# A change to a kernel

A Trainium2 kernel in Tile for eight cores. Each change is traced through the code before it is run; then its result is given, and at the end why.

## The inputs

From the reference program:

~~~python
D_MODEL = 2048
BATCH = 1
SEQ = 256
DEPTH = 1
N_HEADS = 16
N_KV_HEADS = 4
HEAD_DIM = D_MODEL // N_HEADS
GROUP = N_HEADS // N_KV_HEADS
Q_BLOCK = 128
ROPE_THETA = 10000.0
AXIS_DIM = HEAD_DIM // 2
GRID_W = 64
CONV_WIDTH = D_MODEL // 2
CONV_KERNEL = 31
D_FF = 4 * D_MODEL
PLE_DIM = 256
N_BRANCHES = 2
EPS = 1e-6
Q_W = N_HEADS * HEAD_DIM
KV_W = N_KV_HEADS * HEAD_DIM
IN_W = 2 * CONV_WIDTH + Q_W + 2 * KV_W + N_BRANCHES * D_MODEL
kernel_name = "hybrid_conformer_gqa_axial_gated_encoder_block"
_drawn_inputs = setup_float32
def setup_float32(seed: int = 0) -> dict:
    key = jax.random.key(0)
    ks = jax.random.split(key, 24)
    f32 = jnp.float32
    def nrm(k, shape, scale):
        return jax.random.normal(k, shape, f32) * scale
    def gain(k, shape):
        return 1.0 + 0.02 * jax.random.normal(k, shape, f32)
    return {
        "x": nrm(ks[0], (BATCH, SEQ, D_MODEL), 1.0),
        "p": nrm(ks[1], (DEPTH, BATCH, SEQ, PLE_DIM), 1.0),
        "norm_mix": gain(ks[2], (DEPTH, D_MODEL)),
        "w_in": nrm(ks[3], (DEPTH, D_MODEL, IN_W), D_MODEL ** -0.5),
        "w_dw": nrm(ks[4], (DEPTH, CONV_KERNEL, CONV_WIDTH), CONV_KERNEL ** -0.5),
        "conv_ln_g": gain(ks[5], (DEPTH, CONV_WIDTH)),
        "conv_ln_b": nrm(ks[6], (DEPTH, CONV_WIDTH), 0.02),
        "w_conv_proj": nrm(ks[7], (DEPTH, CONV_WIDTH, D_MODEL), CONV_WIDTH ** -0.5),
        "q_norm": gain(ks[8], (DEPTH, HEAD_DIM)),
        "k_norm": gain(ks[9], (DEPTH, HEAD_DIM)),
        "w_attn_proj": nrm(ks[10], (DEPTH, Q_W, D_MODEL), Q_W ** -0.5),
        "w_out": nrm(ks[11], (DEPTH, D_MODEL, D_MODEL), D_MODEL ** -0.5),
        "norm_ffn": gain(ks[12], (DEPTH, D_MODEL)),
        "w_ff1": nrm(ks[13], (DEPTH, D_MODEL, D_FF), D_MODEL ** -0.5),
        "w_ff2": nrm(ks[14], (DEPTH, D_FF, D_MODEL), D_FF ** -0.5),
        "norm_ple": gain(ks[15], (DEPTH, D_MODEL)),
        "w_ple_gate": nrm(ks[16], (DEPTH, D_MODEL, D_MODEL), D_MODEL ** -0.5),
        "w_ple_proj": nrm(ks[17], (DEPTH, PLE_DIM, D_MODEL), PLE_DIM ** -0.5),
        "norm_final": gain(ks[18], (D_MODEL,)),
    }
def setup_float32(seed=0):
    import zlib
    import numpy as np
    out = dict(_drawn_inputs(seed))
    spreads = {}
    factors = {'norm_mix': 7.076,
     'conv_ln_g': 28.752,
     'conv_ln_b': 29.118,
     'q_norm': 8.0,
     'k_norm': 8.0,
     'norm_ffn': 9.369,
     'norm_ple': 200.0,
     'norm_final': 22.427,
     'p': 8.0,
     'w_ple_gate': 8.0,
     'w_ple_proj': 8.0}
    for name, (base, spread) in spreads.items():
        noise = np.random.default_rng([zlib.crc32(name.encode()), seed]).standard_normal(out[name].shape)
        drawn = base * np.exp(spread * noise) if base else spread * noise
        out[name] = __import__('jax').numpy.asarray(drawn.astype(out[name].dtype))
    for name, factor in factors.items():
        out[name] = (out[name] * factor).astype(out[name].dtype)
    return out
def setup_inputs():
    return {k: jnp.asarray(v).astype(jnp.bfloat16) for k, v in setup_float32(0).items()}
~~~

## The kernel

This version passes the check below. Parts that the changes do not touch are left out, as marked.

~~~python
import contextlib
import numpy as np
import concourse.bass as bass
from concourse import mybir
from concourse.kernels.custom_comms.operand import DstId, remote_transfer
from concourse.libnrt import PhysicalAddress, get_dma_mask_from_physical, logical_to_physical_core_id
P = 128
S = 256
D = 2048
KT = D // P
NT = 31
POOL_TAPS = (0, 1, 2)
PE_TAPS = range(3, 31)
EPS = 1e-6
BF = mybir.dt.bfloat16
F16 = mybir.dt.float16
F32 = mybir.dt.float32
FR = mybir.dt.float32r
ALU = mybir.AluOpType
AF = mybir.ActivationFunctionType
AX = mybir.AxisListType.X
ENG = mybir.EngineType
GROUPS = [list(range(8))]
G3S = 2.0 ** -8
KO = list(range(0, KT, 2)) + list(range(1, KT, 2))
def input_shard_spec():
    c = ("core_a", "core_b", "hbm")
    return {
        "w_dw": (None, None, c),
        "conv_ln_g": (None, c),
        "conv_ln_b": (None, c),
# ... lines 32 to 42 left out
def _rope_tables():
    pos = np.arange(S)
    inv = 10000.0 ** (-np.arange(0, 64, 2, dtype=np.float64) / 64)
    row = (pos // 64)[:, None] * inv[None, :]
    col = (pos % 64)[:, None] * inv[None, :]
    cos = np.concatenate([np.cos(row), np.cos(row), np.cos(col), np.cos(col)], 1)
    sin = np.concatenate([-np.sin(row), np.sin(row), -np.sin(col), np.sin(col)], 1)
    t = np.stack([cos, sin], 1).astype(np.float16)
    return t.reshape(2, P, 2, P).transpose(1, 2, 0, 3).reshape(P, 512).copy()
def kernel(tc, ins, outs):
    nc = tc.nc
# ... lines 54 to 63 left out
    ):
        early = es.enter_context(tc.sbuf_pool(name="early", bufs=1))
        cur = [sb]
        def T(shape, dt, name, tag=None):
            return cur[0].tile(shape, dt, name=name, tag=tag or name)
        def E(shape, dt, name, tag=None):
            return early.tile(shape, dt, name=name, tag=tag or name)
        def bank(name):
            return pz.tile([P, 512], F32, name=name, tag="z")
        def tbank(name, dt=F32):
            return pt.tile([P, 512 if dt == F32 else 1024], dt, name=name, tag="t")
        paced = []
        def wload(dst, src, lag=4, after=None):
            i = nc.sync.dma_start(out=dst, in_=src)
            if len(paced) >= lag:
                tc.add_manual_dep(i.ins, paced[-lag].ins.name, sync_dep, reason="pace")
            if after is not None:
                tc.add_manual_dep(i.ins, after.ins.name, sync_dep, reason="behind an exchange")
            paced.append(i)
        pending = []
        def issue(n, after=None, lag=4):
            for _ in range(min(n, len(pending))):
                dst, src = pending.pop(0)
                wload(dst, src, lag, after)
                after = None
        mm = nc.tensor.matmul
        V = nc.vector
        A = nc.scalar
        G = nc.gpsimd
        x_sb = [E([P, D], BF, f"x{b}") for b in range(2)]
        wqkv = E([P, KT, 384], BF, "wqkv")
        rt = E([P, 2, 2, 2, P], F32, "rt")
        wcab = E([P, KT, 256], BF, "wcab")
        diag = E([P, NT, P], BF, "diag")
        cst_mine = T([P, 4], F32, "cst_mine")
        cst_all = T([P, 8, 4], F32, "cst_all")
        def two(shape, dt, name):
            return [T(shape, dt, f"{name}_{b}") for b in range(2)]
        kv_mine = E([P, 2, P], F16, "kv_mine")
        kv_all = E([P, 2, 2, P], F16, "kv_all")
        ab_mine = E([P, 2, S], F16, "ab_mine")
        ab_all = E([P, 2, S], F16, "ab_all")
        y_mine, y_all = two([P, P], F16, "y_mine"), two([P, 8, P], F16, "y_all")
        o_mine, o_all = two([P, 2, P], F16, "o_mine"), two([P, 8, 2, P], F16, "o_all")
        def four(shape, dt, name):
            return [two(shape, dt, f"{name}{b}") for b in range(2)]
        m_mine, m_all = four([P, P], F16, "m_mine"), four([P, 8, P], F16, "m_all")
        h2_mine, h2_all = four([P, P], F16, "h2_mine"), four([P, 8, P], F16, "h2_all")
        s2_mine, s2_all = two([P, 1], F32, "s2_mine"), two([P, 8, 1], F32, "s2_all")
        rs_all = [two([P, 8, P], F16, f"rs_all{b}") for b in range(2)]
        h3_mine = [two([P, P], F16, f"h3_mine{b}") for b in range(2)]
        h3_all = [two([P, 8, P], F16, f"h3_all{b}") for b in range(2)]
        s3_mine, s3_all = two([P, 2], F32, "s3_mine"), two([P, 8, 2], F32, "s3_all")
        x3_mine, x3_all = two([P, 2, P], BF, "x3_mine"), two([P, 8, 2, P], BF, "x3_all")
        s4_mine, s4_all = two([P, 2], F32, "s4_mine"), two([P, 8, 2], F32, "s4_all")
        shared = [cst_all, kv_all, ab_all, *y_all, *o_all, *sum(m_all, []), *sum(h2_all, []), *s2_all, *rs_all[0], *rs_all[1], *h3_all[0], *h3_all[1], *s3_all, *x3_all, *s4_all]
        rowg = E([16, P], BF, "rowg")
        roww = E([NT, P], BF, "roww")
        rows = E([6, P], BF, "rows")
        tab = E([P, 2, 2, P], F16, "tab")
        gq = E([P, 2, P], BF, "gq")
        gfin = T([P, 256], BF, "gfin")
        xo_sb = E([P, 2, 256], BF, "xo_sb")
        wg = E([P, KT, 512], BF, "wg")
        idf = T([P, P], F32, "idf")
        idb = T([P, P], BF, "idb")
        idh = T([P, P], F16, "idh")
        w_in = ins["w_in"][0].rearrange("(k p) n -> p k n", p=P)
        def win(dst, col, n, k0, k1):
            wload(dst, w_in[:, k0:k1, bass.ds(col, n)])
        def load(name, kt, n, step, order=None):
            src = ins[name][0].rearrange("(k p) n -> p k n", p=P)
            n1 = min(n, 1024)
            tiles = [T([P, step, n], BF, f"{name}_{i}") for i in range(kt // step)]
            for i in order or range(kt // step):
                for c in range(0, n, n1):
                    pending.append((tiles[i][:, :, c:c + n1], src[:, i * step:(i + 1) * step, c:c + n1]))
            return lambda k: tiles[k // step][:, k % step, :]
        def loads():
            nc.sync.dma_start(out=rowg[:], in_=ins["norm_mix"][0].rearrange("(k p) -> k p", p=P))
            for c in range(2):
                for b, q in ((0, A), (1, nc.sync)):
                    q.dma_start(out=x_sb[b][:, c * 1024:c * 1024 + 1024], in_=ins["x"][0, b * P:(b + 1) * P, c * 1024:c * 1024 + 1024])
            G.memset(idf[:], 0.0)
            G.affine_select(out=idf[:], in_=idf[:], compare_op=ALU.not_equal, fill=1.0, base=0,
                            pattern=[[-1, P]], channel_multiplier=1)
            G.dma_start(out=roww[:], in_=ins["w_dw"][0])
            G.dma_start(out=rows[0:1, :], in_=ins["conv_ln_g"][:, :])
            G.dma_start(out=rows[1:2, :], in_=ins["conv_ln_b"][:, :])
            G.dma_start(out=rows[2:4, :], in_=ins["norm_ffn"][0].rearrange("(k p) -> k p", p=P))
            G.dma_start(out=rows[4:6, :], in_=ins["norm_ple"][0].rearrange("(k p) -> k p", p=P))
            for c in range(4):
                win(wqkv[:, c * 4:c * 4 + 4, 0:256], pid * 256 + 2048, 256, c * 4, c * 4 + 4)
            for c in range(4):
                win(wcab[:, c * 4:c * 4 + 4, :], pid % 2 * 1024 + pid // 2 * 256, 256, c * 4, c * 4 + 4)
            for c in range(2):
                win(wqkv[:, c * 8:c * 8 + 8, 256:384], pid % 4 // 2 * 512 + pid // 4 * 256 + pid % 2 * 128 + 4096, 128, c * 8, c * 8 + 8)
            nc.sync.dma_start(out=tab[:].rearrange("p a b c -> p (a b c)"), in_=tab_d[:, :])
            nc.sync.dma_start(out=gq[:, 0, :], in_=ins["q_norm"][0].partition_broadcast(P))
            nc.sync.dma_start(out=gq[:, 1, :], in_=ins["k_norm"][0].partition_broadcast(P))
            for w in range(2):
                for c in range(4):
                    pending.append((wg[:, c * 4:c * 4 + 4, w * 256:w * 256 + 256], w_in[:, c * 4:c * 4 + 4, bass.ds(pid * 256 + 5120 + 2048 * w, 256)]))
            wcp = load("w_conv_proj", 8, 256, 4)
            return load("w_attn_proj", KT, 256, 4), wcp, load("w_out", KT, 256, 4)
        ones = T([P, P], F32, "ones")
        onesr = T([P, P], FR, "onesr")
        mhalf = T([P, 4], F32, "mhalf")
        def rsq(ap, n):
            G.tensor_tensor(out=ap, in0=ap, in1=mhalf[:, 0:n], op=ALU.pow)
# ... lines 174 to 176 left out
        ):
            sems = list(cc.sems)
            statj = T([P, 16], F32, "statj")
            def mean_eps(dst, src, n, scale, eps):
                V.tensor_scalar(out=statj[:, 0:n], in0=src, scalar1=scale, scalar2=eps, op0=ALU.mult, op1=ALU.add, accum_out=dst)
            def gather(dst, src, pat="R p n t -> S p R n t", **kw):
                s = sems.pop(0)
                kw = kw or dict(repeat=pat)
                inc = cc.remote_dma_broadcast_einops(dst[:], src[:], remote_sem=s, **kw)
                cc.wait_inc(s, inc, acquire=[dst[:]])
            def to_peers(dst, plan):
                s = sems.pop(0)
                for arm in tc.SwitchCoreId([ENG.Pool], n=256):
                    rank = arm.logical % 8
                    sends = []
                    for src, to, r, engines in plan(rank):
                        phys = logical_to_physical_core_id(arm.logical - rank + r, arm.node_id_4, trn_type="TRN2")
                        assert engines & ~get_dma_mask_from_physical(arm.pa.phys, phys) == 0
                        pa = PhysicalAddress.from_phys(phys)
                        sends.append(remote_transfer(dst_ids=[DstId(rid=pa.rid, pnc=pa.pnc)], dma_engine_mask=engines, remote_sem=s.sem, src=src, dst=to))
                    cc.remote_dma_fused(sends)
                cc.wait_inc(s, 16, acquire=[dst])
            wap, wcp, wout = loads()
            issue(1)
            wz = E([P, S], BF, "wz")
            V.memset(wz[:], 0.0)
            zw = bank("ps_warm")
            def warm(n):
                for _ in range(n):
                    mm(zw[:, 0:S], lhsT=wz[:, 0:P], rhs=wz[:], start=True, stop=True)
            warm(8)
            V.memset(ones[:], 1.0)
            V.memset(mhalf[:], -0.5)
            V.tensor_copy(onesr[:], ones[:])
            act0 = E([P, 1], F32, "act0")
            A.activation(out=act0[:], in_=ones[:, 0:1], func=AF.Tanh)
            pid_j = E([P, 1], F32, "pid_j")
            V.tensor_copy(pid_j[:], ones[:, bass.ds(pid_v, 1)])
            V.tensor_copy(idb[:], idf[:])
            V.tensor_copy(idh[:], idf[:])
            u_pad = E([P, S + NT - 1], F16, "u_pad")
            V.memset(u_pad[:], 0.0)
            cols = T([P, 64], F32, "cols")
            ps = tbank("ps_cols", BF)
            nc.tensor.transpose(ps[:, 0:16], rowg[:], idb[0:16, 0:16])
            V.tensor_copy(cols[:, 0:16], ps[:, 0:16])
            g_mix = cols[:, 0:16]
            hT = E([P, KT, S], F16, "hT")
            warm(4)
            def x_group(b, q, on_act):
                ps = pz.tile([P, 1024], BF, name="ps_x", tag="z")
                for j in range(4):
                    k = q * 4 + j
                    nc.tensor.transpose(ps[:, j * P:(j + 1) * P], x_sb[b][:, k * P:(k + 1) * P], idb[:])
                if not on_act:
                    V.tensor_tensor(
                        out=hT[:, q * 4:(q + 1) * 4, b * P:(b + 1) * P],
                        in0=ps[:, 0:512].rearrange("p (k t) -> p k t", k=4),
                        in1=g_mix[:, q * 4:(q + 1) * 4].unsqueeze(2).to_broadcast([P, 4, P]),
                        op=ALU.mult)
                else:
                    for j in range(4):
                        k = q * 4 + j
                        A.activation(out=hT[:, k, b * P:(b + 1) * P], in_=ps[:, j * P:(j + 1) * P], func=AF.Copy, scale=g_mix[:, k:k + 1])
            for q, b, on_act in ((0, 0, 0), (1, 0, 1), (0, 1, 0), (1, 1, 1), (2, 0, 0), (3, 0, 1), (2, 1, 0), (3, 1, 0)):
                x_group(b, q, on_act)
            ps = tbank("ps_cols2", BF)
            nc.tensor.transpose(ps[:, 0:NT], roww[:], idb[0:NT, 0:NT])
            wdw = T([P, NT], F32, "wdw")
            V.tensor_scalar(out=wdw[:], in0=ps[:, 0:NT], scalar1=0.5, scalar2=None, op0=ALU.mult)
            rx = T([P, 2], F32, "rx")
            rx2 = T([P, 2], F32, "rx2")
            junkx = E([P, D], BF, "junkx")
            for b in range(2):
                A.activation(out=junkx[:], in_=x_sb[b][:], func=AF.Square, accum_out=rx[:, b:b + 1])
            def diags(t0, t1):
                for t in range(t0, t1):
                    V.tensor_scalar(out=diag[:, t, :], in0=idb[:], scalar1=wdw[:, t:t + 1], scalar2=None, op0=ALU.mult)
            diags(3, 24)
            V.tensor_scalar(out=rx[:], in0=rx[:], scalar1=1.0 / D, scalar2=EPS, op0=ALU.mult, op1=ALU.add)
            rsq(rx[:], 2)
            diags(24, 31)
            V.tensor_tensor(out=rx2[:], in0=rx[:], in1=rx[:], op=ALU.mult)
            V.tensor_scalar(out=rx2[:], in0=rx2[:], scalar1=1.0 / P, scalar2=None, op0=ALU.mult)
            dg = E([P, 4, P], FR, "dg")
            for b in range(2):
                V.tensor_scalar(out=dg[:, b, :], in0=idf[:], scalar1=rx[:, b:b + 1], scalar2=None, op0=ALU.mult)
            gsw = E([P, 2, P], F32, "gsw")
            g4 = gq[:].rearrange("p h (a t j) -> p (h a) t j", a=2, t=2)
            gs4 = gsw[:].rearrange("p h (a t j) -> p (h a) t j", a=2, t=2)
            def rope_table(eng, w):
                for t in range(2):
                    eng.tensor_copy(gs4[:, w * 2:w * 2 + 2, t, :], g4[:, w * 2:w * 2 + 2, 1 - t, :])
                eng.tensor_tensor(out=rt[:, w, 0, :, :], in0=tab[:, 0, :, :], in1=gq[:, w, :].unsqueeze(1).to_broadcast([P, 2, P]), op=ALU.mult)
                eng.tensor_tensor(out=rt[:, w, 1, :, :], in0=tab[:, 1, :, :], in1=gsw[:, w, :].unsqueeze(1).to_broadcast([P, 2, P]), op=ALU.mult)
            zq = bank("ps_q")
            for c in range(4):
                for b in range(2):
                    for k in range(c * 4, c * 4 + 4):
                        mm(zq[:, b * 256:b * 256 + 256], lhsT=hT[:, k, b * P:(b + 1) * P], rhs=wqkv[:, k, 0:256], start=(k == 0 and b == 0), stop=(k == KT - 1 and b == 1))
            psc = [bank("ps_c") for n in range(2)]
            def cab(k0, k1):
                for n in range(2):
                    for k in range(k0, k1):
                        mm(psc[n][:, 0:S], lhsT=wcab[:, k, n * P:(n + 1) * P], rhs=hT[:, k, :], start=(k == 0), stop=(k == KT - 1))
            for c in range(3):
                cab(c * 4, c * 4 + 4)
            prx = tbank("ps_rx")
            mm(prx[:, 0:S], lhsT=onesr[:], rhs=dg[:, 0:2, :].rearrange("p a t -> p (a t)"), start=True, stop=True)
            cab(12, KT)
            ps3 = tbank("ps_cols3", BF)
            nc.tensor.transpose(ps3[:, 0:6], rows[:], idb[0:6, 0:6])
            R = E([P, S], F32, "R")
            qT = E([P, 2, S], F16, "qT")
            kT = E([P, S], F16, "kT")
            junk = E([P, P], BF, "junk")
            t1 = E([P, 2, 2, P], F32, "t1")
            t2 = E([P, 2, 2, P], F32, "t2")
            def swapped(b, dst, z, w, nh):
                r = rt[:, w, 1, b, :].rearrange("p (a t j) -> p a t j", a=2, t=2)
                zz = z.rearrange("p h (a t j) -> p h a t j", a=2, t=2)
                dd = dst.rearrange("p h (a t j) -> p h a t j", a=2, t=2)
                for u in range(2):
                    if nh == 1:
                        V.tensor_tensor(out=dd[:, 0, :, u, :], in0=zz[:, 0, :, 1 - u, :], in1=r[:, :, u, :], op=ALU.mult)
                    else:
                        V.tensor_tensor(out=dd[:, :, :, u, :], in0=zz[:, :, :, 1 - u, :], in1=r[:, :, u, :].unsqueeze(1).to_broadcast([P, 2, 2, 32]), op=ALU.mult)
            zq3 = zq[:].rearrange("p (b h d) -> p b h d", b=2, h=2)
            sq = E([P, 2, 2], F32, "sq")
            qn = E([P, 2, 2, P], F16, "qn")
            tb = E([P, S], F32, "tb")
            for b in range(2):
                for h in range(2):
                    A.activation(out=junk[:], in_=zq3[:, b, h, :], func=AF.Square, accum_out=sq[:, b, h:h + 1])
            A.copy(R[:], prx[:, 0:S])
            V.tensor_tensor(out=sq[:], in0=sq[:], in1=rx2[:].unsqueeze(2).to_broadcast([P, 2, 2]), op=ALU.mult)
            V.tensor_scalar(out=sq[:], in0=sq[:], scalar1=EPS, scalar2=None, op0=ALU.add)
            rsq(sq[:].rearrange("p b h -> p (b h)"), 4)
            zk = bank("ps_k")
            for c in range(2):
                for b in range(2):
                    for k in range(c * 8, c * 8 + 8):
                        mm(zk[:, b * P:(b + 1) * P], lhsT=hT[:, k, b * P:(b + 1) * P], rhs=wqkv[:, k, 256:384], start=(k == 0 and b == 0), stop=(k == KT - 1 and b == 1))
            for b in range(2):
                V.tensor_copy(xo_sb[:, b, :], x_sb[b][:, bass.ds(pid_v * 256, 256)])
            for n in range(2):
                iab = V.tensor_tensor(out=ab_mine[:, n, :], in0=psc[n][:, 0:S], in1=R[:], op=ALU.mult)
            def ab_plan(rank):
                to = ab_all[:, rank % 2, :]
                return [(ab_mine[:, n, :], to, rank // 2 * 2 + n, (0x00FF, 0xFF00)[n]) for n in range(2)]
            to_peers(ab_all[:], ab_plan)
            issue(2, after=iab)
            V.tensor_tensor(out=sq[:], in0=sq[:], in1=rx[:].unsqueeze(2).to_broadcast([P, 2, 2]), op=ALU.mult)
            V.tensor_copy(cols[:, 47:53], ps3[:, 0:6])
            rope_table(V, 0)
            A.activation(out=tb[:], in_=ab_all[:, 1, :], func=AF.Tanh, scale=0.5)
            V.scalar_tensor_tensor(out=u_pad[:, 15:15 + S], in0=tb[:], scalar=1.0, in1=ab_all[:, 0, :], op0=ALU.add, op1=ALU.mult)
            for b in range(2):
                ikv = A.activation(out=kv_mine[:, b, :], in_=zk[:, b * P:(b + 1) * P], func=AF.Copy, scale=rx[:, b:b + 1])
            rope_table(G, 1)
            def kv_plan(rank):
                first = rank // 4 * 4 + rank % 2 * 2
                to = kv_all[:, rank % 4 // 2, :, :]
                return [(kv_mine[:], to, first, 0x00FF), (kv_mine[:], to, first + 1, 0xFF00)]
            to_peers(kv_all[:], kv_plan)
            issue(14, after=ikv)
            kx, vt = kv_all[:, 0, :, :], kv_all[:, 1, :, :]
            acc = [E([P, S], F32, f"acc{i}") for i in range(len(POOL_TAPS))]
            sk = E([P, 2], F32, "sk")
            kn = E([P, 2, P], F16, "kn")
            kt1 = E([P, 2, P], F32, "kt1")
            kt2 = E([P, 2, P], F32, "kt2")
            cu = E([P, 2, S], FR, "cu")
            pcv = bank("ps_conv")
            tg = T([P, 2, 2, S], F16, "tg")
            gt = E([P, 2, S], F32, "gt")
            psg = [bank("ps_g")]
            def gate_mm(w, n, k0=0, k1=KT):
                for k in range(k0, k1):
                    mm(psg[w][:, n * S:(n + 1) * S], lhsT=wg[:, k, w * 256 + n * P:w * 256 + (n + 1) * P], rhs=hT[:, k, :], start=(k == 0), stop=(k == KT - 1))
            def gate_ew(w):
                V.tensor_tensor(out=gt[:], in0=psg[w][:].rearrange("p (n t) -> p n t", n=2), in1=R[:].unsqueeze(1).to_broadcast([P, 2, S]), op=ALU.mult)
                A.activation(out=tg[:, w, :, :], in_=gt[:], func=AF.Tanh, scale=0.5)
            gate_mm(0, 0, 0, 4)
            def conv(taps):
                for t in taps:
                    mm(pcv[:, 0:S], lhsT=diag[:, t, :], rhs=u_pad[:, t:t + S], start=(t == PE_TAPS[0]), stop=(t == PE_TAPS[-1]))
            conv(PE_TAPS[:-2])
            for i, t in enumerate(POOL_TAPS):
                A.activation(out=acc[i][:], in_=u_pad[:, t:t + S], func=AF.Copy, scale=wdw[:, t:t + 1])
            for i in range(1, len(POOL_TAPS)):
                G.tensor_tensor(out=acc[0][:], in0=acc[0][:], in1=acc[i][:], op=ALU.add)
            V.tensor_tensor(out=t1[:], in0=zq3, in1=rt[:, 0, 0, :, :].unsqueeze(2).to_broadcast([P, 2, 2, P]), op=ALU.mult)
            for b in range(2):
                swapped(b, t2[:, b, :, :], zq3[:, b, :, :], 0, 2)
            V.tensor_tensor(out=t1[:], in0=t1[:], in1=t2[:], op=ALU.add)
            for b in range(2):
                A.activation(out=junk[:], in_=kx[:, b, :], func=AF.Square, accum_out=sk[:, b:b + 1])
            for b in range(2):
                for h in range(2):
                    A.activation(out=qn[:, b, h, :], in_=t1[:, b, h, :], func=AF.Copy, scale=sq[:, b, h:h + 1])
            V.tensor_tensor(out=kt1[:], in0=kx, in1=rt[:, 1, 0, :, :], op=ALU.mult)
            V.tensor_scalar(out=sk[:], in0=sk[:], scalar1=1.0 / P, scalar2=EPS, op0=ALU.mult, op1=ALU.add)
            rsq(sk[:], 2)
            for b in range(2):
                swapped(b, kt2[:, b:b + 1, :], kx[:, b:b + 1, :], 1, 1)
            V.tensor_tensor(out=kt1[:], in0=kt1[:], in1=kt2[:], op=ALU.add)
            for b in range(2):
                V.tensor_scalar(out=kn[:, b, :], in0=kt1[:, b, :], scalar1=sk[:, b:b + 1], scalar2=None, op0=ALU.mult)
            psq = tbank("ps_qT", F16)
            for h in range(2):
                for b in range(2):
                    nc.tensor.transpose(psq[:, (h * 2 + b) * P:(h * 2 + b + 1) * P], qn[:, b, h, :], idh[:])
            conv(PE_TAPS[-2:])
            gate_mm(0, 0, 4, 5)
            psk = tbank("ps_kT", F16)
            for b in range(2):
                nc.tensor.transpose(psk[:, b * P:(b + 1) * P], kn[:, b, :], idh[:])
            V.tensor_tensor(out=cu[:, 0, :], in0=pcv[:, 0:S], in1=acc[0][:], op=ALU.add)
            V.tensor_copy(kT[:], psk[:, 0:S])
            A.copy(qT[:], psq[:, 0:512].rearrange("p (h t) -> p h t", h=2))
            A.activation(out=cu[:, 1, :], in_=cu[:, 0, :], func=AF.Square)
            gate_mm(0, 0, 5, 9)
            pst = pcv[:, S:S + 8]
            def cst_mms(w):
                for b in range(2):
                    c = (b * 2 + w) * 2
                    mm(pst[:, c:c + 2], lhsT=cu[:, w, b * P:(b + 1) * P], rhs=onesr[:, 0:2], start=True, stop=True)
            cst_mms(0)
            scale = float(P) ** -0.5
            mx = E([P, 2, 2], F32, "mx")
            pe = [E([P, 2, S], F16, f"pe{b}") for b in range(2)]
            l = [E([P, 2], F32, f"l{b}") for b in range(2)]
            dl = E([P, 2, 2, P], F16, "dl")
            pss = [bank("ps_s") for b in range(2)]
            def scores(b):
                for h in range(2):
                    mm(pss[b][:, h * S:(h + 1) * S], lhsT=qT[:, h, b * P:(b + 1) * P], rhs=kT[:], start=True, stop=True)
            def softmax(b):
                V.tensor_reduce(out=mx[:, b, :], in_=pss[b][:].rearrange("p (h s) -> p h s", h=2), axis=AX, op=ALU.max)
                V.tensor_scalar(out=mx[:, b, :], in0=mx[:, b, :], scalar1=-scale, scalar2=None, op0=ALU.mult)
                for h in range(2):
                    A.activation(out=pe[b][:, h, :], in_=pss[b][:, h * S:(h + 1) * S], func=AF.Exp, bias=mx[:, b, h:h + 1], scale=scale, accum_out=l[b][:, h:h + 1])
            def inverse(b):
                V.reciprocal(l[b][:], l[b][:])
                for h in range(2):
                    V.tensor_scalar(out=dl[:, b, h, :], in0=idh[:], scalar1=l[b][:, h:h + 1], scalar2=None, op0=ALU.mult)
            scores(0)
            cst_mms(1)
            scores(1)
            gate_mm(0, 0, 9, 10)
            V.tensor_copy(cst_mine[:], pst[:, 0:8].rearrange("p (c o) -> p c o", o=2)[:, :, 0])
            gather(cst_all, cst_mine, "R p f -> S p R f")
            softmax(0)
            softmax(1)
            st = E([P, 4], F32, "st")
            V.tensor_reduce(out=st[:], in_=cst_all[:].rearrange("p r f -> p f r"), axis=AX, op=ALU.add)
            V.tensor_scalar(out=st[:], in0=st[:], scalar1=1.0 / 1024, scalar2=None, op0=ALU.mult)
            st3 = st[:].rearrange("p (b w) -> p b w", w=2)
# ... lines 436 to 438 left out
            V.tensor_tensor(out=lr3[:, 0, :], in0=st3[:, :, 1], in1=lr3[:, 1, :], op=ALU.subtract)
            V.tensor_scalar(out=lr3[:, 0, :], in0=lr3[:, 0, :], scalar1=0.0, scalar2=EPS, op0=ALU.max, op1=ALU.add)
            rsq(lr[:, 0:2], 2)
            inverse(0)
            inverse(1)
            def dg_part(w):
                V.tensor_tensor(out=dg[:, w * 2:w * 2 + 2, :], in0=idf[:].unsqueeze(1).to_broadcast([P, 2, P]), in1=lr3[:, w, :].unsqueeze(2).to_broadcast([P, 2, P]), op=ALU.mult)
            dg_part(0)
            V.tensor_tensor(out=lr3[:, 1, :], in0=st3[:, :, 0], in1=lr3[:, 0, :], op=ALU.mult)
# ... lines 448 to 453 left out
            for o, a, f in ((g_ple, cols[:, 51:53], G3S), (g_ple256, cols[:, 51:53], G3S * 256), (g_ffnh, g_ffn, 0.5), (lnh, cols[:, 47:49], 0.5)):
                V.tensor_scalar(out=o[:], in0=a, scalar1=f, scalar2=None, op0=ALU.mult)
            pT = E([P, 2, 2, S], F16, "pT")
            def turn_p(kb):
                ps = tbank("ps_pT")
                for b in range(2):
                    for h in range(2):
                        c = h * 2 + b
                        mm(ps[:, c * P:(c + 1) * P], lhsT=pe[b][:, h, kb * P:(kb + 1) * P], rhs=dl[:, b, h, :], start=True, stop=True)
                src = ps[:].rearrange("p (h t) -> p h t", h=2)
                A.copy(pT[:, kb, :, :], src)
            gate_mm(0, 0, 10, KT)
            gate_mm(0, 1)
            psg.append(bank("ps_g"))
            gate_mm(1, 0, 0, 5)
            for kb in range(2):
                turn_p(kb)
            gate_mm(1, 0, 5, 8)
            pb = bank("ps_bst")
            mm(pb[:], lhsT=onesr[:], rhs=dg[:].rearrange("p a t -> p (a t)"), start=True, stop=True)
            gate_mm(1, 0, 8, 14)
            yl = E([P, S], F32, "yl")
            th = E([P, S], F32, "th")
            yg = E([P, S], F32, "yg")
            V.tensor_tensor(out=yl[:], in0=cu[:, 0, :], in1=pb[:, 0:S], op=ALU.mult)
            V.tensor_tensor(out=yl[:], in0=yl[:], in1=pb[:, S:2 * S], op=ALU.subtract)
            A.activation(out=th[:], in_=yl[:], func=AF.Tanh, scale=lnh[:, 0:1], bias=lnh[:, 1:2])
            G.tensor_scalar(out=yg[:], in0=yl[:], scalar1=lnh[:, 0:1], scalar2=lnh[:, 1:2], op0=ALU.mult, op1=ALU.add)
            po = bank("ps_o")
            for h in range(2):
                for kb in range(2):
                    mm(po[:, h * S:(h + 1) * S], lhsT=vt[:, kb, :], rhs=pT[:, kb, h, :], start=(kb == 0), stop=(kb == 1))
            po4 = po[:].rearrange("p (h t) -> p h t", h=2)
            io = [A.copy(o_mine[b][:], po4[:, :, b * P:(b + 1) * P]) for b in range(2)]
            iy = [V.scalar_tensor_tensor(out=y_mine[b][:], in0=th[:, b * P:(b + 1) * P], scalar=1.0, in1=yg[:, b * P:(b + 1) * P], op0=ALU.add, op1=ALU.mult) for b in range(2)]
            gather(y_all[0], y_mine[0], "R p t -> S p R t")
            gather(o_all[0], o_mine[0])
            gather(y_all[1], y_mine[1], "R p t -> S p R t")
            gather(o_all[1], o_mine[1])
            xo = T([P, 2, S], F32, "xo")
            ps = tbank("ps_xo", BF)
            for b in range(2):
                for n in range(2):
                    nc.tensor.transpose(ps[:, n * S + b * P:n * S + (b + 1) * P], xo_sb[:, b, n * P:(n + 1) * P], idb[:])
            A.copy(xo[:], ps[:, 0:512].rearrange("p (n t) -> p n t", n=2))
            gate_ew(0)
            gate_mm(1, 0, 14, KT)
            gate_mm(1, 1)
            xog = T([P, 2, S], F32, "xog")
            for n in range(2):
# ... lines 504 to 507 left out
            cur[0] = late
            wff1 = load("w_ff1", KT, 1024, 1, KO)
            p_sb = T([P, 2, 256], BF, "p_sb")
            wff2 = load("w_ff2", 8, 2048, 1)
            pending.append((p_sb[:], ins["p"][0, 0].rearrange("(b p) c -> p b c", p=P)))
            wple = load("w_ple_proj", 2, 256, 2)
            pending.append((gfin[:], ins["norm_final"][:].partition_broadcast(P)))
            wgate = load("w_ple_gate", KT, 256, 4)
            issue(2, after=iy[1])
            x1 = [T([P, 2, P], F32, f"x1_{b}") for b in range(2)]
            mt = T([P, 4, P], F32, "mt", "fr0")
            for b in range(2):
                tok = slice(b * P, (b + 1) * P)
                pc = bank("ps_mc")
                for n in range(2):
                    for k in range(8):
                        mm(pc[:, n * P:(n + 1) * P], lhsT=wcp(k)[:, n * P:(n + 1) * P], rhs=y_all[b][:, k, :], start=(k == 0), stop=(k == 7))
                V.scalar_tensor_tensor(out=mt[:, b * 2:b * 2 + 2, :], in0=tg[:, 0, :, tok], scalar=1.0, in1=pc[:, 0:256].rearrange("p (n t) -> p n t", n=2), op0=ALU.add, op1=ALU.mult)
                for n in range(2):
                    pm = bank("ps_m")
                    for k in range(KT):
                        mm(pm[:, 0:P], lhsT=wap(k)[:, n * P:(n + 1) * P], rhs=o_all[b][:, k // 2, k % 2, :], start=(k == 0), stop=(k == KT - 1))
                    ma = T([P, P], F32, "ma")
# ... lines 531 to 557 left out
            def ff1_part(b, n0, n1, k0, k1, kouter):
                ks = KO[k0:k1]
                it = [(n, k) for k in ks for n in range(n0, n1)] if kouter else [(n, k) for n in range(n0, n1) for k in ks]
                for n, k in it:
                    mm(pf1[b][n // 4][:, n % 4 * P:(n % 4 + 1) * P], lhsT=wff1(k)[:, n * P:(n + 1) * P], rhs=h2_all[b][k % 2][:, k // 2, :], start=(k == 0 and n % 4 == 0), stop=(k == KT - 1 and n % 4 == 3))
            def ff1_out(b, q):
                fr = T([P, 4, P], F32, "fr", f"fr{q}")
                V.scalar_tensor_tensor(out=fr[:], in0=pf1[b][q][:].rearrange("p (n t) -> p n t", n=4), scalar=0.0,
                                       in1=R2[b][:].unsqueeze(1).to_broadcast([P, 4, P]), op0=ALU.max, op1=ALU.mult)
                A.activation(out=fT[b][:, q * 4:(q + 1) * 4, :], in_=fr[:], func=AF.Square, scale=1.0 / 16)
            def s2(b):
                pst = tbank("ps_s2")
                mm(pst[:, 0:1], lhsT=x1s[b][:, 0, :], rhs=ones[:, 0:1], start=True, stop=True)
                V.tensor_copy(s2_mine[b][:], pst[:, 0:1])
                gather(s2_all[b], s2_mine[b], "R p f -> S p R f")
            def s2_post(b):
                mean_eps(r2[:, b:b + 1], s2_all[b][:].rearrange("p r o -> p (r o)"), 8, 1.0 / D, EPS)
# ... lines 575 to 606 left out
            def ff2(b, n, q):
                pf = bank("ps_f2")
                for j in range(2):
                    c = (q * 2 + j) * 2 + n
                    for k in range(8):
                        mm(pf[:, j * P:(j + 1) * P], lhsT=wff2(k)[:, c * P:(c + 1) * P], rhs=fT[b][:, k, :], start=(k == 0), stop=(k == 7))
                src = pf[:, 0:256].rearrange("p (s t) -> p s t", s=2)
                A.copy(rs_mine[b][n][:, q * 2:(q + 1) * 2, :], src)
            def rs_send(b, n):
                gather(rs_all[b][n], rs_mine[b][n], rearrange="R p S t -> S p R t")
            pleh = T([P, 2, 256], F32, "pleh")
            ppT = T([P, 2, S], BF, "ppT")
            def ple_turn():
                ps = tbank("ps_ppT", BF)
                for b in range(2):
                    for j in range(2):
                        nc.tensor.transpose(ps[:, j * S + b * P:j * S + (b + 1) * P], p_sb[:, b, j * P:(j + 1) * P], idb[:])
                A.copy(ppT[:], ps[:, 0:512].rearrange("p (n t) -> p n t", n=2))
            def ple():
                psl = tbank("ps_ple")
                for b in range(2):
                    for j in range(2):
                        mm(psl[:, b * 256:(b + 1) * 256], lhsT=ppT[:, j, b * P:(b + 1) * P], rhs=wple(j), start=(j == 0), stop=(j == 1))
                A.activation(out=pleh[:], in_=psl[:].rearrange("p (b n) -> p b n", b=2), func=AF.Copy, scale=0.5)
# ... lines 631 to 648 left out
            def reduce_x2(b, n):
                pxs = T([P, P], F32, f"pxs{(b + n) % 2}")
                V.tensor_reduce(out=pxs[:], in_=rs_all[b][n][:].rearrange("p r t -> p t r"), axis=AX, op=ALU.add)
                V.scalar_tensor_tensor(out=h3_mine[b][n][:], in0=pxs[:], scalar=g_ple256[:, n:n + 1], in1=x1g[b][:, n, :], op0=ALU.mult, op1=ALU.add)
                gather(h3_all[b][n], h3_mine[b][n], "R p t -> S p R t")
                x2c[b, n] = T([P, P], F32, f"x2c{b}{n}")
                V.scalar_tensor_tensor(out=x2c[b, n][:], in0=pxs[:], scalar=256.0, in1=x1[b][:, n, :], op0=ALU.mult, op1=ALU.add)
            def turn_x2(b, n):
                cs = slice(n * P, (n + 1) * P)
                pxt = tbank("ps_x2t")
                nc.tensor.transpose(pxt[:, 0:P], x2c[b, n][:], idf[:])
                A.copy(x2t[b][:, cs], pxt[:, 0:P])
                A.activation(out=junk3[:, cs], in_=pxt[:, 0:P], func=AF.Square, accum_out=s3_mine[b][:, n:n + 1])
# ... lines 662 to 673 left out
            def s3_send(b):
                gather(s3_all[b], s3_mine[b], "R p f -> S p R f")
            r3 = [T([P, 1], F32, f"r3{b}") for b in range(2)]
            th3 = [T([P, 256], F32, f"th3{b}") for b in range(2)]
            def stat3(b):
                mean_eps(r3[b][:], s3_all[b][:].rearrange("p r o -> p (r o)"), 16, 4 * G3S * G3S / D, 4 * G3S * G3S * EPS)
                rsq(r3[b][:], 1)
            pgs = {}
            def gate_mms(b, n, hs=(0, 1)):
                if n == 0:
                    pgs[b] = [bank("ps_gate") for h in range(2)]
                for h in hs:
                    for r in range(8):
                        mm(pgs[b][h][:, 0:P], lhsT=h3_all[b][n][:, r, :], rhs=wgate(r * 2 + n)[:, h * P:(h + 1) * P], start=(n == 0 and r == 0), stop=(n == 1 and r == 7))
            def gate_tanh(b, h):
                A.activation(out=th3[b][:, h * P:(h + 1) * P], in_=pgs[b][h][:, 0:P], func=AF.Tanh, scale=r3[b][:])
            x3 = [T([P, P], F32, f"x3{h}") for h in range(2)]
            def x3_cs(h):
                return slice(h * P, (h + 1) * P)
            def x3_mul(b, h):
                V.scalar_tensor_tensor(out=x3[h][:], in0=th3[b][:, x3_cs(h)], scalar=1.0, in1=pleh[:, b, x3_cs(h)], op0=ALU.add, op1=ALU.mult)
            def x3_add(b, h):
                V.tensor_tensor(out=x3[h][:], in0=x3[h][:], in1=x2t[b][:, x3_cs(h)], op=ALU.add)
            def x3_square(b, h):
                A.activation(out=junk3[:, x3_cs(h)], in_=x3[h][:], func=AF.Square, accum_out=s4_mine[b][:, h:h + 1])
            def x3_gain(b, h):
                V.tensor_tensor(out=x3_mine[b][:, h, :], in0=x3[h][:], in1=gfin[:, h * P:(h + 1) * P], op=ALU.mult)
            def x3_send(b, h):
                gather(x3_all[b][:, :, h, :], x3_mine[b][:, h, :], "R p f -> S p R f")
            def s4_send(b):
                gather(s4_all[b], s4_mine[b], "R p f -> S p R f")
            r4 = T([P, 2], F32, "r4")
            def stat4(b):
                r = r4[:, b:b + 1]
                mean_eps(r, s4_all[b][:].rearrange("p r o -> p (r o)"), 16, 1.0 / D, EPS)
                rsq(r, 1)
            ot = [T([P, D], BF, f"ot{b}") for b in range(2)]
            def final(b, c0, c1, on_act):
                r = r4[:, b:b + 1]
                src = x3_all[b][:].rearrange("p r h f -> p (r h f)")[:, c0:c1]
                if on_act:
                    A.activation(out=ot[b][:, c0:c1], in_=src, func=AF.Copy, scale=r)
                else:
                    V.tensor_scalar(out=ot[b][:, c0:c1], in0=src, scalar1=r, scalar2=None, op0=ALU.mult)
                nc.sync.dma_start(out=out[0, b * P:(b + 1) * P, c0:c1], in_=ot[b][:, c0:c1])
# ... lines 719 to 780 left out
~~~

## The check

Each version is built for the chip and then run in the instruction-level simulator with its race detector on. The run must end, and the outputs must be finite and agree with the reference within bounds. A version can fail by a data race, a semaphore race, a deadlock, NaN or inf, wrong values, a read of memory that it has not written, or a refusal by the build. The simulator fills memory that was never written with NaN and refuses most reads of bytes that still belong to an earlier tile. Tile gives a tile its slot at its first write; tiles of one tag take their slots in the order in which the code first writes them, while other ready work may be reordered; a deadlock over slots is found when the kernel is built. The race detector takes semaphore waits and drains, with what follows from them, as order. Queue order serves between TensorE's matmuls and transposes, except in the row-tile case below; on another engine it does not order a compute instruction's write after an earlier compute instruction's read, whatever the distance. It also counts as data races, when nothing orders them, two engines on one PSUM bank and 32-partition quadrant, reads included; two matmuls from different row tiles of one tiling mode into one bank and quadrant; and two Pool instructions in which different Q7 cores both read or both write the same 16 partitions, the cores being counted from each operand's start partition. A wait on an engine's compute instruction covers its earlier compute instructions. Most reads of SBUF or PSUM bytes last written under another tensor's name are refused, padding included.

## Change 1, to the kernel above

~~~diff
--- before.py
+++ after.py
@@ -9,8 +9,7 @@
 D = 2048
 KT = D // P
 NT = 31
-POOL_TAPS = (0, 1, 2)
-PE_TAPS = range(3, 31)
+NSH = 17
 EPS = 1e-6
 BF = mybir.dt.bfloat16
 F16 = mybir.dt.float16
@@ -94,7 +93,7 @@
         wqkv = E([P, KT, 384], BF, "wqkv")
         rt = E([P, 2, 2, 2, P], F32, "rt")
         wcab = E([P, KT, 256], BF, "wcab")
-        diag = E([P, NT, P], BF, "diag")
+        diag = E([P, 2, NSH, P], BF, "diag")
         cst_mine = T([P, 4], F32, "cst_mine")
         cst_all = T([P, 8, 4], F32, "cst_all")
         def two(shape, dt, name):
@@ -102,7 +101,7 @@
         kv_mine = E([P, 2, P], F16, "kv_mine")
         kv_all = E([P, 2, 2, P], F16, "kv_all")
         ab_mine = E([P, 2, S], F16, "ab_mine")
-        ab_all = E([P, 2, S], F16, "ab_all")
+        ab_all = E([P, 2, 2, P], F16, "ab_all")
         y_mine, y_all = two([P, P], F16, "y_mine"), two([P, 8, P], F16, "y_all")
         o_mine, o_all = two([P, 2, P], F16, "o_mine"), two([P, 8, 2, P], F16, "o_all")
         def four(shape, dt, name):
@@ -118,7 +117,7 @@
         s4_mine, s4_all = two([P, 2], F32, "s4_mine"), two([P, 8, 2], F32, "s4_all")
         shared = [cst_all, kv_all, ab_all, *y_all, *o_all, *sum(m_all, []), *sum(h2_all, []), *s2_all, *rs_all[0], *rs_all[1], *h3_all[0], *h3_all[1], *s3_all, *x3_all, *s4_all]
         rowg = E([16, P], BF, "rowg")
-        roww = E([NT, P], BF, "roww")
+        roww = E([2 * NSH, 2, 2, 64], BF, "roww")
         rows = E([6, P], BF, "rows")
         tab = E([P, 2, 2, P], F16, "tab")
         gq = E([P, 2, P], BF, "gq")
@@ -147,7 +146,8 @@
             G.memset(idf[:], 0.0)
             G.affine_select(out=idf[:], in_=idf[:], compare_op=ALU.not_equal, fill=1.0, base=0,
                             pattern=[[-1, P]], channel_multiplier=1)
-            G.dma_start(out=roww[:], in_=ins["w_dw"][0])
+            for q in range(2):
+                G.dma_start(out=roww[2 - q:2 - q + NT, :, q, :], in_=ins["w_dw"][0].rearrange("t (g c) -> t g c", g=2))
             G.dma_start(out=rows[0:1, :], in_=ins["conv_ln_g"][:, :])
             G.dma_start(out=rows[1:2, :], in_=ins["conv_ln_b"][:, :])
             G.dma_start(out=rows[2:4, :], in_=ins["norm_ffn"][0].rearrange("(k p) -> k p", p=P))
@@ -196,6 +196,7 @@
                         sends.append(remote_transfer(dst_ids=[DstId(rid=pa.rid, pnc=pa.pnc)], dma_engine_mask=engines, remote_sem=s.sem, src=src, dst=to))
                     cc.remote_dma_fused(sends)
                 cc.wait_inc(s, 16, acquire=[dst])
+            V.memset(roww[:], 0.0)
             wap, wcp, wout = loads()
             issue(1)
             wz = E([P, S], BF, "wz")
@@ -214,7 +215,7 @@
             V.tensor_copy(pid_j[:], ones[:, bass.ds(pid_v, 1)])
             V.tensor_copy(idb[:], idf[:])
             V.tensor_copy(idh[:], idf[:])
-            u_pad = E([P, S + NT - 1], F16, "u_pad")
+            u_pad = E([P, 2, P + NSH - 1], F16, "u_pad")
             V.memset(u_pad[:], 0.0)
             cols = T([P, 64], F32, "cols")
             ps = tbank("ps_cols", BF)
@@ -241,21 +242,31 @@
             for q, b, on_act in ((0, 0, 0), (1, 0, 1), (0, 1, 0), (1, 1, 1), (2, 0, 0), (3, 0, 1), (2, 1, 0), (3, 1, 0)):
                 x_group(b, q, on_act)
             ps = tbank("ps_cols2", BF)
-            nc.tensor.transpose(ps[:, 0:NT], roww[:], idb[0:NT, 0:NT])
-            wdw = T([P, NT], F32, "wdw")
-            V.tensor_scalar(out=wdw[:], in0=ps[:, 0:NT], scalar1=0.5, scalar2=None, op0=ALU.mult)
+            for g in range(2):
+                nc.tensor.transpose(ps[:, g * 64:g * 64 + 2 * NSH], roww[:, g, :, :].rearrange("t p c -> t (p c)"), idb[0:2 * NSH, 0:2 * NSH])
+            wdw = T([P, 2, NSH, 2], BF, "wdw")
+            V.tensor_scalar(out=wdw[:], in0=ps[:, 0:128].rearrange("p (g t) -> p g t", g=2)[:, :, 0:2 * NSH].rearrange("p g (s q) -> p g s q", q=2), scalar1=0.5, scalar2=None, op0=ALU.mult)
             rx = T([P, 2], F32, "rx")
             rx2 = T([P, 2], F32, "rx2")
             junkx = E([P, D], BF, "junkx")
             for b in range(2):
                 A.activation(out=junkx[:], in_=x_sb[b][:], func=AF.Square, accum_out=rx[:, b:b + 1])
-            def diags(t0, t1):
-                for t in range(t0, t1):
-                    V.tensor_scalar(out=diag[:, t, :], in0=idb[:], scalar1=wdw[:, t:t + 1], scalar2=None, op0=ALU.mult)
-            diags(3, 24)
+            id2 = E([P, 64], BF, "id2")
+            V.tensor_tensor(out=id2[:], in0=idb[:, 0:64], in1=idb[:, 64:P], op=ALU.add)
+            idw = E([P, 2 * P], FR, "idw")
+            V.tensor_scalar(out=idw[:], in0=wz[:], scalar1=1.0, scalar2=None, op0=ALU.mult)
+            V.tensor_copy(idw[:, 64:64 + P], idf[:])
+            def diags(g, s0, s1):
+                n = s1 - s0
+                V.tensor_tensor(
+                    out=diag[:, g, s0:s1, :].rearrange("p s (q c) -> p s q c", q=2),
+                    in0=id2[:].unsqueeze(1).unsqueeze(1).to_broadcast([P, n, 2, 64]),
+                    in1=wdw[:, g, s0:s1, :].unsqueeze(3).to_broadcast([P, n, 2, 64]),
+                    op=ALU.mult)
+            diags(0, 0, NSH)
             V.tensor_scalar(out=rx[:], in0=rx[:], scalar1=1.0 / D, scalar2=EPS, op0=ALU.mult, op1=ALU.add)
             rsq(rx[:], 2)
-            diags(24, 31)
+            diags(1, 0, NSH)
             V.tensor_tensor(out=rx2[:], in0=rx[:], in1=rx[:], op=ALU.mult)
             V.tensor_scalar(out=rx2[:], in0=rx2[:], scalar1=1.0 / P, scalar2=None, op0=ALU.mult)
             dg = E([P, 4, P], FR, "dg")
@@ -320,17 +331,18 @@
             for b in range(2):
                 V.tensor_copy(xo_sb[:, b, :], x_sb[b][:, bass.ds(pid_v * 256, 256)])
             for n in range(2):
-                iab = V.tensor_tensor(out=ab_mine[:, n, :], in0=psc[n][:, 0:S], in1=R[:], op=ALU.mult)
+                iab = V.tensor_tensor(out=ab_mine[:, n, :].rearrange("c (p j) -> c p j", p=2), in0=psc[n][:, 0:S].rearrange("c (j p) -> c p j", p=2),
+                                      in1=R[:].rearrange("c (j p) -> c p j", p=2), op=ALU.mult)
             def ab_plan(rank):
-                to = ab_all[:, rank % 2, :]
-                return [(ab_mine[:, n, :], to, rank // 2 * 2 + n, (0x00FF, 0xFF00)[n]) for n in range(2)]
+                return [(ab_mine[g * 64:(g + 1) * 64, n, q * P:(q + 1) * P], ab_all[q * 64:(q + 1) * 64, rank % 2, g, :],
+                         rank // 2 * 2 + n, 3 << (2 * (n * 4 + g * 2 + q))) for n in range(2) for g in range(2) for q in range(2)]
             to_peers(ab_all[:], ab_plan)
             issue(2, after=iab)
             V.tensor_tensor(out=sq[:], in0=sq[:], in1=rx[:].unsqueeze(2).to_broadcast([P, 2, 2]), op=ALU.mult)
             V.tensor_copy(cols[:, 47:53], ps3[:, 0:6])
             rope_table(V, 0)
-            A.activation(out=tb[:], in_=ab_all[:, 1, :], func=AF.Tanh, scale=0.5)
-            V.scalar_tensor_tensor(out=u_pad[:, 15:15 + S], in0=tb[:], scalar=1.0, in1=ab_all[:, 0, :], op0=ALU.add, op1=ALU.mult)
+            A.activation(out=tb[:], in_=ab_all[:, 1, :, :].rearrange("p g j -> p (g j)"), func=AF.Tanh, scale=0.5)
+            V.scalar_tensor_tensor(out=u_pad[:, :, NSH // 2:NSH // 2 + P], in0=tb[:].rearrange("p (g j) -> p g j", g=2), scalar=1.0, in1=ab_all[:, 0, :, :], op0=ALU.add, op1=ALU.mult)
             for b in range(2):
                 ikv = A.activation(out=kv_mine[:, b, :], in_=zk[:, b * P:(b + 1) * P], func=AF.Copy, scale=rx[:, b:b + 1])
             rope_table(G, 1)
@@ -341,7 +353,6 @@
             to_peers(kv_all[:], kv_plan)
             issue(14, after=ikv)
             kx, vt = kv_all[:, 0, :, :], kv_all[:, 1, :, :]
-            acc = [E([P, S], F32, f"acc{i}") for i in range(len(POOL_TAPS))]
             sk = E([P, 2], F32, "sk")
             kn = E([P, 2, P], F16, "kn")
             kt1 = E([P, 2, P], F32, "kt1")
@@ -358,14 +369,10 @@
                 V.tensor_tensor(out=gt[:], in0=psg[w][:].rearrange("p (n t) -> p n t", n=2), in1=R[:].unsqueeze(1).to_broadcast([P, 2, S]), op=ALU.mult)
                 A.activation(out=tg[:, w, :, :], in_=gt[:], func=AF.Tanh, scale=0.5)
             gate_mm(0, 0, 0, 4)
-            def conv(taps):
-                for t in taps:
-                    mm(pcv[:, 0:S], lhsT=diag[:, t, :], rhs=u_pad[:, t:t + S], start=(t == PE_TAPS[0]), stop=(t == PE_TAPS[-1]))
-            conv(PE_TAPS[:-2])
-            for i, t in enumerate(POOL_TAPS):
-                A.activation(out=acc[i][:], in_=u_pad[:, t:t + S], func=AF.Copy, scale=wdw[:, t:t + 1])
-            for i in range(1, len(POOL_TAPS)):
-                G.tensor_tensor(out=acc[0][:], in0=acc[0][:], in1=acc[i][:], op=ALU.add)
+            for g in range(2):
+                for t in range(NSH):
+                    mm(pcv[:, g * P:(g + 1) * P], lhsT=diag[:, g, t, :], rhs=u_pad[:, g, t:t + P], start=(t == 0), stop=(t == NSH - 1))
+            cp = E([P, 2, P], FR, "cp")
             V.tensor_tensor(out=t1[:], in0=zq3, in1=rt[:, 0, 0, :, :].unsqueeze(2).to_broadcast([P, 2, 2, P]), op=ALU.mult)
             for b in range(2):
                 swapped(b, t2[:, b, :, :], zq3[:, b, :, :], 0, 2)
@@ -375,6 +382,8 @@
             for b in range(2):
                 for h in range(2):
                     A.activation(out=qn[:, b, h, :], in_=t1[:, b, h, :], func=AF.Copy, scale=sq[:, b, h:h + 1])
+                    if b == 0 and h == 0:
+                        A.copy(cp[:], pcv[:, 0:S].rearrange("p (g j) -> p g j", g=2))
             V.tensor_tensor(out=kt1[:], in0=kx, in1=rt[:, 1, 0, :, :], op=ALU.mult)
             V.tensor_scalar(out=sk[:], in0=sk[:], scalar1=1.0 / P, scalar2=EPS, op0=ALU.mult, op1=ALU.add)
             rsq(sk[:], 2)
@@ -383,21 +392,25 @@
             V.tensor_tensor(out=kt1[:], in0=kt1[:], in1=kt2[:], op=ALU.add)
             for b in range(2):
                 V.tensor_scalar(out=kn[:, b, :], in0=kt1[:, b, :], scalar1=sk[:, b:b + 1], scalar2=None, op0=ALU.mult)
+            gate_mm(0, 0, 4, 9)
+            for q in (1, 0):
+                c = S + (1 - q) * P
+                for g in range(2):
+                    o = 64 + q * 64 - g * 64
+                    mm(pcv[:, c:c + P], lhsT=idw[q * 64:(q + 1) * 64, o:o + P], rhs=cp[q * 64:(q + 1) * 64, g, :], start=(g == 0), stop=(g == 1))
+            gate_mm(0, 0, 9, 11)
             psq = tbank("ps_qT", F16)
             for h in range(2):
                 for b in range(2):
                     nc.tensor.transpose(psq[:, (h * 2 + b) * P:(h * 2 + b + 1) * P], qn[:, b, h, :], idh[:])
-            conv(PE_TAPS[-2:])
-            gate_mm(0, 0, 4, 5)
             psk = tbank("ps_kT", F16)
             for b in range(2):
                 nc.tensor.transpose(psk[:, b * P:(b + 1) * P], kn[:, b, :], idh[:])
-            V.tensor_tensor(out=cu[:, 0, :], in0=pcv[:, 0:S], in1=acc[0][:], op=ALU.add)
+            V.tensor_copy(cu[:, 0, :], pcv[:, S:2 * S])
             V.tensor_copy(kT[:], psk[:, 0:S])
+            A.activation(out=cu[:, 1, :], in_=cu[:, 0, :], func=AF.Square)
             A.copy(qT[:], psq[:, 0:512].rearrange("p (h t) -> p h t", h=2))
-            A.activation(out=cu[:, 1, :], in_=cu[:, 0, :], func=AF.Square)
-            gate_mm(0, 0, 5, 9)
-            pst = pcv[:, S:S + 8]
+            pst = pcv[:, 0:8]
             def cst_mms(w):
                 for b in range(2):
                     c = (b * 2 + w) * 2
@@ -424,7 +437,6 @@
             scores(0)
             cst_mms(1)
             scores(1)
-            gate_mm(0, 0, 9, 10)
             V.tensor_copy(cst_mine[:], pst[:, 0:8].rearrange("p (c o) -> p c o", o=2)[:, :, 0])
             gather(cst_all, cst_mine, "R p f -> S p R f")
             softmax(0)
@@ -462,7 +474,7 @@
                         mm(ps[:, c * P:(c + 1) * P], lhsT=pe[b][:, h, kb * P:(kb + 1) * P], rhs=dl[:, b, h, :], start=True, stop=True)
                 src = ps[:].rearrange("p (h t) -> p h t", h=2)
                 A.copy(pT[:, kb, :, :], src)
-            gate_mm(0, 0, 10, KT)
+            gate_mm(0, 0, 11, KT)
             gate_mm(0, 1)
             psg.append(bank("ps_g"))
             gate_mm(1, 0, 0, 5)
@@ -485,7 +497,8 @@
                     mm(po[:, h * S:(h + 1) * S], lhsT=vt[:, kb, :], rhs=pT[:, kb, h, :], start=(kb == 0), stop=(kb == 1))
             po4 = po[:].rearrange("p (h t) -> p h t", h=2)
             io = [A.copy(o_mine[b][:], po4[:, :, b * P:(b + 1) * P]) for b in range(2)]
-            iy = [V.scalar_tensor_tensor(out=y_mine[b][:], in0=th[:, b * P:(b + 1) * P], scalar=1.0, in1=yg[:, b * P:(b + 1) * P], op0=ALU.add, op1=ALU.mult) for b in range(2)]
+            half = lambda t, b: t[:].rearrange("c (p j) -> c p j", p=2)[:, :, b * 64:(b + 1) * 64]
+            iy = [V.scalar_tensor_tensor(out=y_mine[b][:].rearrange("c (j p) -> c p j", p=2), in0=half(th, b), scalar=1.0, in1=half(yg, b), op0=ALU.add, op1=ALU.mult) for b in range(2)]
             gather(y_all[0], y_mine[0], "R p t -> S p R t")
             gather(o_all[0], o_mine[0])
             gather(y_all[1], y_mine[1], "R p t -> S p R t")
~~~

### Trace

1. The hunks, in order.
 - Constants: `POOL_TAPS` and `PE_TAPS` go; `NSH = 17` arrives.
 - `diag` becomes [P, 2, 17, P], `ab_all` [P, 2, 2, P] and `roww` [34, 2, 2, 64].
 - The `w_dw` load becomes two DMAs into shifted rows of `roww`, after a new `V.memset(roww[:], 0.0)`.
 - `u_pad` becomes [P, 2, 144].
 - Two transposes of 34 rows go into `ps_cols2`; `wdw` becomes BF [P, 2, 17, 2].
 - New `id2` and `idw`; `diags` becomes one `tensor_tensor` per g.
 - `ab_mine` is written phase-major, and `ab_plan` makes eight sends.
 - tanh and the `u_pad` write take the new shapes.
 - `acc`, its ScalarE products and its Pool adds go.
 - The convolution is 2 x 17 matmuls into `pcv[:, 0:256]`, copied to `cp`. Four matmuls from `idw` and `cp` fill `pcv[:, 256:512]`.
 - `cu` is copied from there; `pst` moves to `pcv[:, 0:8]`.
 - The `gate_mm(0, 0, ...)` pieces are recut.
 - `iy` puts the tokens back in order.

2. Are all bytes of `roww` written before the transposes? The memset covers [34, 256]. The q=0 DMA then fills rows 2..32 of `[:, :, 0, :]`, and q=1 fills rows 1..31 of `[:, :, 1, :]`. The two are disjoint in the free dimension, and Tile orders each after the memset. Rows 0 and 33, and the remaining ends, stay zero. Row 2-q+31 reaches at most 33, inside 34. Closed.

3. Is the tap index right? Output 2j+q needs w[t] at input 2j+q+t-15. With input phase p and slot j+s-8, t = 2s+p-q-1. Row r of `roww` in phase p holds t = r-2+p. With r = 2s+q', t = 2s+q'-2+p, so q' = 1-q: the output phase is reversed in `diag`. For s=0, q'=0, p=0, t = -2, a zero row. For s=8, q'=1, p=0, t=15, the centre for even outputs. For s=16, q'=1, p=1, t=32, row 33, zero. The reversal is undone by `c = S + (1 - q) * P`: q=1 lands in columns 256..383 (even tokens), q=0 in 384..511 (odd).

4. The transposes put 34 bf16 columns at 0 and at 64. The counts are even and start on 4-byte words, so each element lands where addressed. The read takes `[:, :, 0:34]` of each 64, all written. `wdw` halves bf16 values, which is exact short of underflow.

5. `diags`: in0 is `id2` broadcast to [P, 17, 2, 64], in1 is `wdw` broadcast over 64, and out is `diag[:, g]` of the same shape. Each operand has three free dimensions, which the Trainium skill gives as the tensor-tensor layout. `id2[p, c]` is 1 where p % 64 == c, because the two halves of `idb` are added. All operands start at partition 0. Correct.

6. `idw`: `wz` is [P, 256] and zeroed earlier, so the scaled copy writes all 256 columns as zero. Then `idw[:, 64:192]` takes `idf`. For q=1, g=0, o=128 and the slice ends at 256; for q=0, g=1, o=0. On partition q*64+c the one sits at 64+q*64+c, which is c+g*64 past o. Output row g*64+c therefore gets `cp[q*64+c, g, :]`. The values are right.

7. Exchange: for n=0 the masks 3<<0, 3<<2, 3<<4 and 3<<6 cover 0x00FF; for n=1 they cover 0xFF00. These are subsets of the former masks, so the assertion sees nothing new. Each destination gets four sends on two engines from each of two ranks: 16 engine completions, the number `cc.wait_inc(s, 16, ...)` takes, as with two eight-engine sends before. The destinations `ab_all[q*64:(q+1)*64, rank % 2, g, :]` tile the whole buffer over q, g and the two ranks. Nothing is left unwritten.

8. `u_pad` is memset, then columns 8..135 of each g are written. The convolution reads t..t+127, with t at most 16, ending at 144. In bounds.

9. PSUM groups in `pcv`: g=0 runs t=0..16 to its stop before g=1's `start` clears the bank's bits, so no open sum is lost. `A.copy(cp[:], ...)` reads columns 0..255 under Tile's same-bank ordering between engines, before the selection matmuls. `pst` over columns 0..7 is written after `cp` was read, since it depends on `cu`, which depends on `cp`. Those accesses are ordered.

10. Do the four selection matmuls keep the row-tile rule? Their operands are `lhsT=idw[q * 64:(q + 1) * 64, o:o + P], rhs=cp[q * 64:(q + 1) * 64, g, :]`. Trips 1 and 2 (q=1) read partitions 64..127, K=64, and write `pcv[:, 256:384]`. Trips 3 and 4 (q=0) read partitions 0..63, K=64, and write `pcv[:, 384:512]`. The row tile follows the operands' start partition, so the pairs lie in two row tiles, 64 and 0, of one mode: 64 rows by 128 columns. Both outputs cover partitions 0..127, all four quadrants, in the one 2 KiB bank of `pcv`. Disjoint columns do not help, because collisions go by bank and quadrant.

11. Could something order trip 2 against trip 3? All four need the same `cp` and `idw`, so no new wait falls on trip 3. Between these two TensorE instructions, both writing the one tile `pcv`, Tile gives queue order only. The Trainium skill's PSUM page says that different row tiles may not access one bank at the same time and that software must synchronise them; it measured two such writes raising the collision error. Nothing in the loop reads the bank in between: the `cu` copy comes after all four, and `gate_mm(0, 0, 9, 11)` follows the loop. The float32r dtype is tied there to a forced column group, which M=128 already fills; no forced row group is stated. The suspicion stands.

12. Do other places share this? The transposes of `rowg`, `roww` and `rows` all start at partition 0. The convolution and `cst_mms` use all 128 rows. Only the q loop changes row tile within one mode.

13. Statistics and token order: `cst_mms` takes `cu[:, w, b*P:(b+1)*P]`, now phase b instead of token block b. `yl` multiplies `cu` by `pb` in that same column order. `half(th, b)` takes j = 64b..64b+63 of both phases and writes column 2(j-64b)+p of `y_mine[b]`. Token order is restored. A few lines of the `lr` arithmetic are left out; nothing printed there conflicts.

14. `gate_mm(0, 0)` covers 0-4, 4-9, 9-11 and 11-16, once each. Space: `diag` +768, `roww` +256, `idw` and `cp` 1024 each and `id2` 128, against 3072 freed from `acc`; growth is small.

15. The arithmetic, the exchange and the initialisation hold. The one fault is step 10: matmuls from row tiles 64 and 0 into the same bank and quadrants of `pcv`, back to back, with no wait. It follows from the code on any schedule that leaves the two pairs without a semaphore between them, and the detector counts it. The forecast is a data race. The remaining doubt is whether float32r matmuls with K=64 are treated as row tiles.

Verdict before the run: it fails with a data race (chance of passing: 10 in 100).

### Result

The version failed with a data race.

~~~text
concourse.bass_interp.WorkerRaceCondition: Worker process crashed during simulation: 4 (exit code 1), 5 (exit code 1)
Worker 4 raised bass_rust.PsumBankConflict: PSUM bank conflict (core 3): PE WRITE(ps_conv_1023) and the earlier PE WRITE(ps_conv_1023) both use PSUM bank 6, partitions 0-31, and nothing orders them: the earlier instruction is PE instruction #377 and engine PE is only synchronized with PE instructions through #365. PSUM collision: two Tensor Engine matmuls from different row tiles (stationary operands at SBUF partitions 64 and 0, tiling mode 64x128) write the same PSUM bank quadrant (partitions 0-127 and 0-127) without ordering. The PE array runs different row tiles of one tiling mode concurren [cut]
Prior Instruction I-1095 :  PE Matmult out=[dt.float32@ps_conv_1023_set+256:[[512, 128], [1, 128]]] in=[dt.float32r@cp_1065_set+16512:[[256, 64], [1, 128]], dt.float32r@idw_334_set+16448:[[256, 64], [1, 128]]] start_tensor_calc=False stop_tensor_calc=True tile_size=(64, 128) tile_position=(64, 0)  layer=timed_kernel
Current Instruction I-1096 :  PE Matmult out=[dt.float32@ps_conv_1023_set+384:[[512, 128], [1, 128]]] in=[dt.float32r@cp_1065_set:[[256, 64], [1, 128]], dt.float32r@idw_334_set+64:[[256, 64], [1, 128]]] start_tensor_calc=True stop_tensor_calc=False tile_size=(64, 128) tile_position=(0, 0)  layer=timed_kernel
Prior Instruction Traceback:
File "kernel.py", line 400, in kernel
mm(pcv[:, c:c + P], lhsT=idw[q * 64:(q + 1) * 64, o:o + P], rhs=cp[q * 64:(q + 1) * 64, g, :], start=(g == 0), stop=(g == 1))
Current Instruction Traceback:
File "kernel.py", line 400, in kernel
~~~

## Trying a fix

Steps 10 and 11 found it: I-1095 is trip 2 (position (64, 0), `ps_conv` offset 256), I-1096 trip 3 (position (0, 0), offset 384), and PE is synchronised only through #365. A repair must separate the banks; the `q=0` pair gets its own `tbank`, and `cu` is copied in halves.

~~~diff
--- before.py
+++ after.py
@@ -394,9 +394,10 @@
                 V.tensor_scalar(out=kn[:, b, :], in0=kt1[:, b, :], scalar1=sk[:, b:b + 1], scalar2=None, op0=ALU.mult)
             gate_mm(0, 0, 4, 9)
+            podd = tbank("ps_odd")
             for q in (1, 0):
-                c = S + (1 - q) * P
+                sel = (podd[:, 0:P], pcv[:, S:S + P])[q]
                 for g in range(2):
                     o = 64 + q * 64 - g * 64
-                    mm(pcv[:, c:c + P], lhsT=idw[q * 64:(q + 1) * 64, o:o + P], rhs=cp[q * 64:(q + 1) * 64, g, :], start=(g == 0), stop=(g == 1))
+                    mm(sel, lhsT=idw[q * 64:(q + 1) * 64, o:o + P], rhs=cp[q * 64:(q + 1) * 64, g, :], start=(g == 0), stop=(g == 1))
             gate_mm(0, 0, 9, 11)
             psq = tbank("ps_qT", F16)
@@ -407,5 +408,6 @@
             for b in range(2):
                 nc.tensor.transpose(psk[:, b * P:(b + 1) * P], kn[:, b, :], idh[:])
-            V.tensor_copy(cu[:, 0, :], pcv[:, S:2 * S])
+            V.tensor_copy(cu[:, 0, 0:P], pcv[:, S:S + P])
+            V.tensor_copy(cu[:, 0, P:S], podd[:, 0:P])
             V.tensor_copy(kT[:], psk[:, 0:S])
             A.activation(out=cu[:, 1, :], in_=cu[:, 0, :], func=AF.Square)
~~~

Row tile 64 writes only `pcv` and row tile 0 only `ps_odd`, two live tiles in two banks, so the collision is gone. The new tile takes a slot of tag `t` before `ps_qT`, and the number of slots is not printed. Its release waits only for the second `cu` copy, which needs neither transpose, so even one slot gives no cycle. A second fault hidden behind the first, in the exchange or in the numerical bounds, is the main remaining risk. Chance of passing: 83 in 100.

The patched version passed the check.

The run confirms that the two row tiles no longer meet in one bank and that tag `t` has room for `ps_odd`; the patched version was not run on a chip. The patch cures the fault and keeps the change. It gives up one more turn of a `t` slot and a single `cu` copy. "A repair must separate the banks" is false: operands of 128 rows, or a wait between the pairs, would also do.

## Why change 1 failed

The check states the deciding rule: queue order does not serve between different row tiles of one tiling mode in the same bank and quadrant. The Trainium skill's PSUM page agrees, leaving their synchronisation to software. Before the change, every matmul into `pcv` had operands of 128 rows, so no row tile changed there and queue order was enough.

The hazard is real on the chip too. The PSUM page measured such writes raising error 1004 at four or more fp32 columns, and these have 128. This kernel was not run on a chip.

The trace in hindsight. The forecast was right, for the right cause. Step 10 decided it, and step 11 singled out trip 2 against trip 3.

Step 8 is loose in one figure: "reads t..t+127, with t at most 16, ending at 144". Here 144 is the open end of the slice; the last column read is 16+127 = 143, inside the 144 columns, so the step holds.

The doubt in step 15, whether float32r matmuls with K=64 count as row tiles, is settled for the detector by `tile_size=(64, 128)`.

Step 13 left the unprinted `lr` lines open. The trace named no second fault, and the patched version's pass agrees with its closing the exchange and tap arithmetic in the simulator.

To carry over. When a change slices matmul operands to fewer than 128 rows, compare the start partitions of successive matmuls into one PSUM bank. If they fall in different row tiles of one tiling mode and share a quadrant, disjoint columns and queue order do not make them safe.
